# A change to a kernel

A Trainium2 kernel in Tile. Each change is traced through the code before it is run; then its result is given, and at the end why.

## The inputs

From the reference program:

~~~python
D_MODEL = 1024
BATCH = 1
SEQ = 1024
DEPTH = 1
DEC_BATCH = 1
DEC_SEQ = 64
PAST_LEN = 128
CHUNK = 64
PLE_DIM = 256
W_A = D_MODEL
N_BLOCKS_A = 16
BLOCK_A = W_A // N_BLOCKS_A
CONV_W = 4
LRU_C = 8.0
N_HEADS_B = 16
HEAD_DIM = 64
W_B = N_HEADS_B * HEAD_DIM
Q_BLOCK = 128
N_BRANCH = 2
D_IN_TOTAL = 2 * W_A + 4 * W_B + N_HEADS_B + N_BRANCH * D_MODEL
EPS = 1e-6
kernel_name = "hawk_fox_parallel_stream_step"
_drawn_inputs = setup_inputs
def setup_inputs(seed: int = 0) -> dict:
    key = jax.random.key(seed)
    ks = jax.random.split(key, 32)
    f32 = jnp.float32
    nrm = lambda k, shape, s=1.0: (jax.random.normal(k, shape, f32) * s)
    u_a = jax.random.uniform(ks[20], (DEPTH, W_A), f32, minval=0.9, maxval=0.999)
    a0 = u_a ** (1.0 / LRU_C)
    return {
        "x_prompt": nrm(ks[0], (BATCH, SEQ, D_MODEL)),
        "x_sample": nrm(ks[1], (DEC_BATCH, DEC_SEQ, D_MODEL)),
        "p_prompt": nrm(ks[2], (DEPTH, BATCH, SEQ, PLE_DIM)),
        "p_sample": nrm(ks[3], (DEPTH, DEC_BATCH, DEC_SEQ, PLE_DIM)),
        "cache_k": nrm(ks[4], (DEPTH, DEC_BATCH, PAST_LEN, N_HEADS_B, HEAD_DIM)),
        "cache_v": nrm(ks[5], (DEPTH, DEC_BATCH, PAST_LEN, N_HEADS_B, HEAD_DIM)),
        "cache_logf": jax.nn.log_sigmoid(3.0 + nrm(ks[6], (DEPTH, DEC_BATCH, PAST_LEN, N_HEADS_B))),
        "state_h": nrm(ks[7], (DEPTH, DEC_BATCH, W_A), 0.5),
        "state_conv": nrm(ks[8], (DEPTH, DEC_BATCH, CONV_W - 1, W_A)),
        "w_in": nrm(ks[9], (DEPTH, D_MODEL, D_IN_TOTAL), D_MODEL ** -0.5),
        "conv_w": nrm(ks[10], (DEPTH, CONV_W, W_A), 0.5),
        "conv_b": nrm(ks[11], (DEPTH, W_A), 0.01),
        "w_rg_a": nrm(ks[12], (DEPTH, N_BLOCKS_A, BLOCK_A, BLOCK_A), BLOCK_A ** -0.5),
        "b_rg_a": nrm(ks[13], (DEPTH, W_A), 0.01),
        "w_rg_x": nrm(ks[14], (DEPTH, N_BLOCKS_A, BLOCK_A, BLOCK_A), BLOCK_A ** -0.5),
        "b_rg_x": nrm(ks[15], (DEPTH, W_A), 0.01),
        "a_param": jnp.log(a0) - jnp.log1p(-a0),
        "b_f": 3.0 + nrm(ks[16], (DEPTH, N_HEADS_B), 0.5),
        "w_branch": nrm(ks[17], (DEPTH, N_BRANCH, W_A, D_MODEL), W_A ** -0.5),
        "w_o": nrm(ks[18], (DEPTH, D_MODEL, D_MODEL), D_MODEL ** -0.5),
        "g_pre": 1.0 + nrm(ks[19], (DEPTH, D_MODEL), 0.01),
        "g_post": 1.0 + nrm(ks[21], (DEPTH, D_MODEL), 0.01),
        "w_ple_gate": nrm(ks[22], (DEPTH, D_MODEL, D_MODEL), D_MODEL ** -0.5),
        "w_ple_proj": nrm(ks[23], (DEPTH, PLE_DIM, D_MODEL), PLE_DIM ** -0.5),
        "g_ple": 1.0 + nrm(ks[24], (DEPTH, D_MODEL), 0.01),
    }
def setup_inputs(seed=0):
    import zlib
    import numpy as np
    out = dict(_drawn_inputs(seed))
    spreads = {}
    factors = {'cache_logf': 14.419,
     'b_rg_a': 46.096,
     'b_rg_x': 42.548,
     'g_pre': 5.664,
     'g_post': 42.057,
     'g_ple': 64.0,
     'state_conv': 2.946,
     'conv_b': 5.969}
    for name, (base, spread) in spreads.items():
        noise = np.random.default_rng([zlib.crc32(name.encode()), seed]).standard_normal(out[name].shape)
        drawn = base * np.exp(spread * noise) if base else spread * noise
        out[name] = __import__('jax').numpy.asarray(drawn.astype(out[name].dtype))
    for name, factor in factors.items():
        out[name] = (out[name] * factor).astype(out[name].dtype)
    return out
~~~

## The kernel

This version passes the check below. Parts that the changes do not touch are left out, as marked.

~~~python
import heapq
from collections import deque
import concourse.bass as bass
import concourse.tile as tile
from concourse import mybir
F32 = mybir.dt.float32
F32R = mybir.dt.float32r
AF = mybir.ActivationFunctionType
ALU = mybir.AluOpType
AX = mybir.AxisListType
P = 128
D = 1024
KT = D // P
SEQ = 1024
DEC = 64
T = SEQ + DEC
NBLK = SEQ // P
PAST = 128
NH = 16
# ... lines 20 to 26 left out
CH = [(0, 364), (364, 364), (728, 360)]
# ... lines 28 to 32 left out
W_SC = 1092
# ... lines 34 to 43 left out
class Pool:
    def __init__(self, tc, **kw):
        self.guard = tc.tile_pool(**kw)
        self.pool = self.guard.__enter__()
    def tile(self, *a, **kw):
        return self.pool.tile(*a, **kw)
    def close(self):
        self.guard.__exit__(None, None, None)
def hybrid_step(tc, a, o):
# ... lines 53 to 55 left out
    def sb(name, bufs=1, side=None):
        kw = {"side": side} if side else {}
        return Pool(tc, name=name, bufs=bufs, reuse_waits="tile", **kw)
    def ps(name, bufs=1):
# ... lines 60 to 64 left out
    def sub(eng, out, in0, in1):
        return eng.tensor_tensor(out=out, in0=in0, in1=in1, op=ALU.subtract)
# ... lines 67 to 92 left out
    pool.affine_select(out=ident[:, :], in_=ident[:, :], compare_op=ALU.is_equal, fill=0.0,
# ... lines 94 to 96 left out
    for j in range(2):
        m = mask_s[j * HD:(j + 1) * HD, PAST:]
        pool.affine_select(out=m, in_=m, compare_op=ALU.is_ge, fill=NEG,
# ... lines 100 to 122 left out
    def half_log1p_exp_neg_abs(pl, x, w, name):
        e, s, q = (pl.tile([P, w], F32, name=f"{name}_{k}")[:, :] for k in "esq")
# ... lines 125 to 139 left out
    def passes(out, pairs):
        for i, ((ah, al), (bh, bl)) in enumerate(pairs):
            three(out, ah, al, bh, bl, i == 0, i == len(pairs) - 1)
    def passes_half(out, pairs):
        n = len(pairs)
        for i, (xhl, (bh, bl)) in enumerate(pairs):
            if i == 0:
                pe.matmul(out, xhl, bh, start=True, stop=False)
            pe.matmul(out[:DEC, :], xhl[:, :DEC], bl, start=False, stop=False)
            if i > 0:
                pe.matmul(out, xhl, bh, start=False, stop=(i == n - 1))
    def panel_steps(pl, wh, wl, xs, evac, chunks=CH):
        for c, (t0, n) in enumerate(chunks):
            acc = pl.tile([P, 512], F32, name="acc", tag="acc")
            for k in range(KT):
                three(acc[:, :n], wh[:, k, :], wl[:, k, :], xs[k][0][:, t0:t0 + n], xs[k][1][:, t0:t0 + n],
                      k == 0, k == KT - 1)
                if k == KT - 1:
                    evac(c, t0, n, acc[:, :n])
                yield
    def run(steps):
        for _ in steps:
            pass
    def chunk(steps):
        for _ in range(KT):
            next(steps)
    w_in = a["w_in"]
    w_br = a["w_branch"]
    order = tc.manual_schedule(engines={pe.engine})
    order.__enter__()
    wpool = sb("wpool", bufs=2)
    w_raw = wpool.tile([P, 2 * KT * P], F32, name="w_raw", bufs=1)
    raw_pair = w_raw.rearrange("p (k n) -> p k n", k=KT)
    raw_half = [w_raw[:, i * KT * P:(i + 1) * KT * P] for i in range(2)]
    def panels(src):
        return [src[..., i * P:(i + 1) * P] for i in range(2)]
    def cols(c, n=2):
        return w_in[:, c:c + n * P]
    gates = deque((cols(c + k * P), (d[k], d[k + 1])) for c, d in ((C_MA, d_ma), (C_MB, d_mb), (C_GB, d_gb))
                  for k in range(0, KT, 2))
    quads = [([cols(c + p * P)], ((t, p), (t, p + 1))) for p in range(0, NP, 2) for c, t in ((C_K, "k"), (C_Q, "q"))]
    some = [(cols(C_XA, 1), d_x0)] + [(cols(C_GA + k * P, 1), d_ga[k]) for k in GA_EARLY]
    for (s1, d1), (s2, d2) in (some[:2], some[2:]):
        quads.append(([s1, s2], (("r", d1), ("r", d2))))
    for _ in range(MORE):
        src, (d1, d2) = gates.pop()
        quads.append(([src], (("r", d1), ("r", d2))))
    gates[7] = cols(C_MB + (KT - 2) * P, 1), (d_mb[KT - 2],)
    n_gates = len(gates)
    branch_a = []
    for k in range(KT):
        branch_a += [("x", k + 1)] if k + 1 < KT else []
        branch_a += [("g", k)] if k not in GA_EARLY else []
    branch_a.insert(-1, ("f", KT - 1))
    later = deque([(cols({"x": C_XA, "g": C_GA, "f": C_MB}[t] + k * P, 1), ((t, k),)) for t, k in branch_a]
                  + [(w_br[i * D:(i + 1) * D, k * P:(k + 2) * P], ((t, k), (t, k + 1)))
                     for i, t in enumerate("ab") for k in range(0, KT, 2)])
    held_back = [True]
    n_single = [0]
    ahead = deque()
    def load_panel(dst, src, pin=lambda inst: inst):
        n = KT // 4
        for i in range(4):
            pin(sp.dma_start(dst[:, i * n:(i + 1) * n, :], src[i * n * P:(i + 1) * n * P].rearrange(
                "(k p) n -> p k n", p=P)))
    def look_ahead():
        while len(ahead) < 2:
            if held_back[0] and len(gates) <= n_gates - PLAIN // 2:
                return
            if not (gates or later):
                return
            src, tags = (gates or later)[0]
            if any(not e[3] and max(len(tags), e[4]) > 1 for e in ahead):
                return
            (gates or later).popleft()
            if len(tags) > 1:
                dst = raw_pair
                raws_ = panels(raw_pair)
            else:
                dst = raw_half[n_single[0] % 2].rearrange("p (k n) -> p k n", k=KT)
                raws_ = [dst]
                n_single[0] += 1
# ... lines 222 to 232 stand in the diff
                pool.dma_start(wl[:, :, :], raw, accum_op=ALU.add)
# ... lines 234 to 247 stand in the diff
        s = s or wpool.tile([P, GC], F32, name="st")
        copy_act(s[:, :n], z)
        act.dma_start(dst[:, t0:t0 + n], s[:, :n])
    mm = ps("mm", bufs=2)
    xpool = sb("xpool")
    XH = [xpool.tile([P, 4, T], F32R, name=f"xh{g}") for g in range(2)]
    XL = [xpool.tile([P, 4, T], F32R, name=f"xl{g}") for g in range(2)]
    xs = [(XH[k // 4][:, k % 4, :], XL[k // 4][:, k % 4, :]) for k in range(KT)]
    p1t = ps("p1t", bufs=2)
    p1v = ps("p1v", bufs=4)
    p1 = sb("p1")
    flp = sb("flp", side="right")
    fl = flp.tile([P, NBLK + 1, NH], F32, name="fl")
    lp = flp.tile([P, NH], F32, name="lp")
    bf = p1.tile([P, NH], F32, name="bf")
    x_src = [(a["x_prompt"][b * P:(b + 1) * P, :], P, b * P) for b in range(NBLK)]
    x_src.append((a["x_sample"], DEC, SEQ))
    wvh = p1.tile([P, KT, 1040], F32R, name="wvh")
    wvl = p1.tile([P, KT, 1040], F32R, name="wvl")
    wf_raw = p1.tile([P, KT, NH], F32, name="wf_raw")
    xsl = p1.tile([P, KT, P], F32R, name="xsl")
    p1x = sb("p1x")
    g_pre = p1x.tile([P, D], F32, name="g_pre")
    x_in = []
    x_nm = {}
    def load_x(b):
        src, n, _ = x_src[b]
        t = p1x.tile([P, D], F32, name="x_in", tag="x_in", bufs=2)
        sp.dma_start(t[:n, :], src)
        x_in.append(t)
    raws = {}
    def load_wv(k):
        if k in (3, 4):
            raw = raw_half[k - 3]
        else:
            raw = p1x.tile([P, D], F32, name="wv_raw", tag="wv_raw", bufs=3)
        sp.dma_start(raw[:, :], w_in[k * P:(k + 1) * P, C_V:C_V + D])
        raws[k] = raw
    def split_wv(k):
        raw = raws.pop(k)
        copy_act(wvh[:, k, :D], raw[:, :])
        sub(dve, wvl[:, k, :D], raw[:, :], f(wvh[:, k, :D]))
    def square_x(b):
        _, n, t0 = x_src[b]
        x = x_in[b]
        xn = p1x.tile([P, D], F32, name="xn", tag="xn", bufs=1)
        ss = tiny(n, "ss")
        act.activation(out=xn[:n, :], in_=x[:n, :], func=AF.Square, accum_out=ss)
        x_nm[b] = xn, ss
    def rstd_x(b):
        r = tiny(x_src[b][1], "r_r")
        rstd_of(x_nm[b][1], r, 1.0 / D)
        x_nm[b] = x_nm[b][0], r
    def scale_x(b):
        _, n, _ = x_src[b]
        x = x_in[b]
        xn, r = x_nm[b]
        for c in (slice(0, D // 2), slice(D // 2, D)):
            dve.scalar_tensor_tensor(out=xn[:n, c], in0=x[:n, c], scalar=r, in1=g_pre[:n, c],
                                     op0=ALU.mult, op1=ALU.mult)
        x_nm[b] = xn
    def norm_x(b):
        square_x(b)
        rstd_x(b)
        scale_x(b)
    def turn_x(b):
        _, n, t0 = x_src[b]
        xn = x_nm.pop(b)
        for g in range(2):
            tp = p1t.tile([P, 4, P], F32, name="tp", tag="tp")
            for j in range(4):
                k = 4 * g + j
                pe.transpose(tp[:, j, :n], xn[:n, k * P:(k + 1) * P], ident[:n, :n])
            h, l = XH[g][:, :, t0:t0 + n], XL[g][:, :, t0:t0 + n]
            copy_act(h, tp[:, :, :n])
            sub(dve, l, tp[:, :, :n], f(h))
            if n == DEC:
                pool.tensor_copy(xsl[:, 4 * g:4 * g + 4, :DEC], f(h))
                pool.tensor_copy(xsl[:, 4 * g:4 * g + 4, DEC:], f(l))
    turned = {}
# ... lines 328 to 346 left out
    def turn_diag(b):
        x, dg = x_in[b], turned[b]
        turned[b] = [p1t.tile([P, 4, P], F32, name="tp", tag="tp") for _ in range(2)]
        for k in range(KT):
            pe.matmul(turned[b][k // 4][:, k % 4, :], x[:, k * P:(k + 1) * P], dg[:, :], start=True, stop=True)
    def x_hi(b, ks):
        for k in ks:
            copy_act(xs[k][0][:, b * P:(b + 1) * P], turned[b][k // 4][:, k % 4, :], scale=gT[:, k:k + 1])
    def x_lo(b, ks):
        for k in ks:
            h, l = (t[:, b * P:(b + 1) * P] for t in xs[k])
# ... lines 358 to 370 left out
    g_p = mm.tile([P, 512], F32, name="g_p", tag="acc")
# ... lines 372 to 378 left out
    pair = [[p1v.tile([P, 512], F32, name="vacc", tag="vacc") for _ in VCH]]
    pair.append([p1v.tile([P, 512], F32, name="vacc", tag="vacc"),
                 mm.tile([P, 512], F32, name="acc", tag="acc"), mm.tile([P, 512], F32, name="acc", tag="acc")])
    def rows(b, ks):
        for k in ks:
            xh, xl = (t[:, b * P:(b + 1) * P] for t in xs[k])
            for p in (0, 2, 1):
                for c, (_, w) in enumerate(VCH):
                    wh, wl = weights(k, c)
                    pe.matmul(pair[b][c][:, :w], xl if p == 2 else xh, wl if p == 1 else wh,
# ... lines 389 to 408 left out
    for ks in (range(2, 4), range(4, KT)):
        x_hi(0, ks)
        x_lo(0, ks)
# ... lines 412 to 423 left out
    at = 0
# ... lines 425 to 430 left out
    def evac_v(b, c, acc):
        _, n, t0 = x_src[b]
# ... lines 433 to 479 left out
    for b in range(2, NBLK + 1):
        _, n, t0 = x_src[b]
        for c, (_, w) in enumerate(VCH):
            acc = p1v.tile([P, 512], F32, name="vacc", tag="vacc")
            if b < NBLK:
                passes(acc[:, :w], [((xs[k][0][:, t0:t0 + P], xs[k][1][:, t0:t0 + P]), weights(k, c))
# ... lines 486 to 500 left out
        if b == 4:
# ... lines 502 to 508 left out
            for i, t in enumerate(blk(0, 1)):
                sp.dma_start(d_b12[i], f(t))
        elif b == 5:
# ... lines 512 to 515 left out
        if b == NBLK - 2:
            look_ahead()
            split_next(dve)
        elif b == NBLK - 1:
            plain_1 = panel()
# ... lines 521 to 526 left out
    def gate_panel(tag, w, room=lambda c: None):
        return panel_steps(mm, *w, xs, lambda c, t0, n, z: spill(tag[1], t0, n, z, room(c)))
# ... lines 529 to 534 left out
    def split_pair(i, raws_, got):
        a1, a2 = raws_
        a11, a12, a21, a22 = a1[:, :4, :], a1[:, 4:, :], a2[:, :4, :], a2[:, 4:, :]
        def split(pl, names, parts, bufs):
            n = 4 * len(names)
            sfx = "" if pl is wpool else str(n)
            wh = pl.tile([P, n, P], F32R, name="wh" + sfx, tag="wh" + sfx, bufs=bufs)
            wl = pl.tile([P, n, P], F32R, name="wl" + sfx, tag="wl" + sfx, bufs=bufs)
            for i_, x in enumerate(parts):
                ks_ = slice(4 * i_, 4 * i_ + x.shape[1])
                copy_act(wh[:, ks_, :], x)
                sub(dve, wl[:, ks_, :], x, f(wh[:, ks_, :]))
            for i_, name in enumerate(names):
                got[name] = wh[:, 4 * i_:4 * i_ + 4, :], wl[:, 4 * i_:4 * i_ + 4, :]
# ... lines 549 to 554 left out
        split(wpool, ("a11", "a12"), [a1[:, :, :]], 2)
        yield
        split(sp_, ("s2", "s3"), [s2, a21], 1)
        yield
        split(wpool, ("s1", "a22"), [s1, a22], 2)
        yield
        split(sp_, ("s4",), [s4], 1)
# ... lines 562 to 565 left out
    chunk(steps)
# ... lines 567 to 570 left out
    chunk(steps)
    split_half(ra, T2, 1)
    plain_2 = panel()
# ... lines 574 to 583 left out
    pairs.append(load_pair(1))
# ... lines 585 to 587 left out
    chunk(steps)
    next(first_split)
    chunk(steps)
# ... lines 591 to 598 left out
    def running_sums():
        tri = p1b.tile([P, P], F32, name="tri")
        pool.memset(tri[:, :], 1.0)
        pool.affine_select(out=tri[:, :], in_=tri[:, :], compare_op=ALU.is_ge, fill=0.0,
# ... lines 603 to 616 left out
        s_p = mm.tile([P, 512], F32, name="cum_p", tag="acc")
# ... lines 618 to 629 left out
        cs = p1b.tile([P, 2, NH], F32, name="cs")
        dve.tensor_copy(cs[:, 0, :], cs_p)
        dve.tensor_copy(cs[:DEC, 1, :], cs_p2[:DEC, :])
        yield
        yield
        for b in range(NBLK):
            ct = mm.tile([P, 512], F32, name="ct", tag="acc")[:NH, :P]
# ... lines 637 to 645 left out
        cs_t = mm.tile([P, 512], F32, name="cs_t", tag="acc")
        pe.transpose(cs_t[:NH, :PAST], cs[:, 0, :], ident[:, :])
        pe.transpose(cs_t[:NH, PAST:PAST + DEC], cs[:DEC, 1, :], ident[:DEC, :DEC])
# ... lines 649 to 677 left out
    def product(acc, a, b, first):
        (ah, al), (bh, bl) = a, b
        for k in range(4):
            for p, (l, r) in enumerate(((ah, bh), (ah, bl), (al, bh))):
                for c in range(2):
                    pe.matmul(acc[:, c, :CW], l[:, k, :], r[:, k, c * CW:(c + 1) * CW],
                              start=(first and k == 0 and p == 0), stop=(k == 3 and p == 2),
                              skip_group_check=not first)
    def keys_out(p, ss, c0, t0, blocks):
        cols = slice(p * P, (p + 2) * P)
        tp = mm.tile([P, 512], F32, name="tpk", tag="acc")
        c = c0
        for i, n in enumerate(blocks):
            for j, s in enumerate(ss):
                pe.transpose(tp[:n, (2 * i + j) * P:(2 * i + j + 1) * P], s[:, c:c + n], ident[:, :])
            c += n
        for i, n in enumerate(blocks):
            n_st[0] += 1
            st = (wpool.tile([P, GC], F32, name="st") if n_st[0] % 3 else
# ... lines 697 to 702 left out
    def put(kind, arg, z, in1, h):
# ... lines 704 to 722 left out
        if kind == "k":
            kept[arg, h] = s
            p = arg - arg % 2
            if (p, h) in kept and (p + 1, h) in kept:
                ss = [kept.pop((p + j, h)) for j in range(2)]
                c = 0
                for blocks in ((P, P), (P, P), (HT - 4 * P,)) if h == 0 else ((P, P), (P, SEQ - HT - 3 * P), (DEC,)):
                    owed.append((n_prod[0] + 1, lambda c=c, blocks=blocks: keys_out(p, ss, c, h * HT + c, blocks)))
                    c += sum(blocks)
    def seven(i, w, ahead_, last):
# ... lines 733 to 740 left out
        def part(name):
            return sp_.tile([P, 2, CW], F32, name=name, tag=name, bufs=1)[:, :, :]
# ... lines 743 to 747 left out
        p1 = part("p1_")
# ... lines 749 to 752 left out
        u2 = part("u2_")
        dve.tensor_tensor(out=u2, in0=zb, in1=p1, op=ALU.add)
        tcc, zc = bank()
        if last:
            mul(tcc, w["s1"], T1, True)
            for j, t in enumerate(blk(0, 1)):
# ... lines 759 to 763 left out
        u3 = part("u3_")
# ... lines 765 to 776 left out
    for i in range(len(quads)):
        nxt, w_nxt = None, {}
        last = i + 1 == len(quads)
        if not last:
            if i + 2 < len(quads):
                pairs.append(load_pair(i + 2))
# ... lines 783 to 791 left out
    first_fill = panel()
# ... lines 793 to 809 left out
    pool.affine_select(out=mask[:, SEQ - P:], in_=mask[:, SEQ - P:], compare_op=ALU.is_ge, fill=NEG,
                       base=0, pattern=[[-1, P]], channel_multiplier=1)
    LS = PAST + DEC
# ... lines 813 to 820 left out
    pool.affine_select(out=rows[:, :HD], in_=rows[:, :HD], compare_op=ALU.is_ge, fill=0.0,
                       base=3, pattern=[[0, HD]], channel_multiplier=-1)
    pool.affine_select(out=rows[:, HD:P], in_=rows[:, HD:P], compare_op=ALU.is_ge, fill=0.0,
# ... lines 824 to 837 left out
    def book(engine, at, ns, do=None):
# ... lines 839 to 868 left out
    def book_split():
        if ahead and ahead[0][2] is None:
            e = ahead[0]
            raw = e[1]
            wh = wpool.tile([P, KT, P], F32R, name="wh")
            wl = wpool.tile([P, KT, P], F32R, name="wl")
            e[2] = wh, wl
            def low():
                sub(dve, wl[:, :, :], raw, f(wh[:, :, :]))
                e[3] = True
                look_ahead()
            at = book("A", now[0] + 5000.0, A_W, lambda: copy_act(wh[:, :, :], raw))
            book("D", at, D_W, low)
    def filler():
        left = deque()
        nxt = first_fill
        while True:
# ... lines 886 to 890 left out
            (_, dst), w = nxt
            nxt = None
            book_split()
            def evac(c, t0, n, z, dst=dst):
# ... lines 895 to 897 left out
                left.append(book("A", now[0] + 497.0 + HOP_PE, A_ST, do))
            for _ in panel_steps(mm, *w, xs, evac):
# ... lines 900 to 920 left out
    def load_sample(p):
# ... lines 922 to 928 left out
        t["ks"] = [p2.tile([P, LS], F32R, name=f"ks{i}", tag=f"ks{i}", bufs=1) for i in "hl"]
        for i in range(2):
            sp.dma_start(f(t["ks"][i][:, PAST:]), d_k[i, p][:, SEQ:])
# ... lines 932 to 938 left out
        at = book("D", now[0] + HOP_PE, per(D_MAX, n), lambda: dve.tensor_tensor_reduce(
            out=s[:, :n], in0=s[:, :n], in1=m, scale=-1.0, scalar=-NEG, op0=ALU.add, op1=ALU.min, accum_out=nm))
        free = book("A", at, per(A_EXP, n), lambda: act.activation(
            out=pr[:, :n], in_=s[:, :n], func=AF.Exp, scale=-1.0, bias=nm, accum_out=sm))
        at = book("D", free, D_INV, lambda: dve.reciprocal(out=sm, in_=sm))
# ... lines 944 to 963 left out
    def turn(u, g, q2, pr):
# ... lines 965 to 975 left out
        for i, (kb, par) in enumerate(blocks):
# ... lines 977 to 981 left out
        at = book("A", now[0] + HOP_PE, per(A_HI, 512 - o0), high)
# ... lines 983 to 989 left out
    def values(u, g, h, q2):
# ... lines 991 to 996 left out
        for j in range(2):
# ... lines 998 to 1001 left out
            tc.declare_no_dep(pe.matmul(pv[:, :256], v, th[:, c], start=False, stop=(g == q2 and j == 1)).ins, high.ins,
                              reason="ordered through the low part")
# ... lines 1004 to 1008 left out
        def join():
            dve.tensor_tensor(out=y[:, :], in0=pv[:HD, :256], in1=lo[:, :], op=ALU.add)
            y_left.append((d_y[h // 2][(h % 2) * HD:(h % 2 + 1) * HD, q2 * 256:(q2 + 1) * 256], y))
            leave(1)
        at = book("A", now[0] + HOP_PE, A_LO, lambda: copy_act(lo[:, :], pv[HD:, :256]))
        v_free.popleft()
        v_free.append(book("D", at, D_Y, join))
    def sample_keys(p):
# ... lines 1017 to 1020 left out
        kh, kl = (x[:, :PAST] for x in t["ks"])
        at = book("A", now[0] + HOP_PE, per(A_HI, P), lambda: copy_act(kh, tp[:, :P]))
        return book("D", at, per(D_LO, P), lambda: sub(dve, kl, tp[:, :P], f(kh)))
    def sample_scores(p):
        t = smp[p]
        s = p2s.tile([P, 512], F32, name="s1", tag="s1")
        three(s[:, :LS], *(x[:, :] for x in qs + t["ks"]), True, False)
# ... lines 1028 to 1039 left out
        at = book("A", now[0] + HOP_PE, per(A_HI, P), lambda: copy_act(pt[:, 0, :], tp[:, :P]))
        return book("A", at - HOP, per(A_HI, P), lambda: copy_act(pt[:DEC, 1, :], tp[:DEC, P:2 * P]))
    def sample_values(p):
# ... lines 1043 to 1048 left out
        at = now[0] + HOP_PE
        for j in range(2):
            js = slice(j * HD, (j + 1) * HD)
            at = book("D", at, D_YS, lambda js=js: dve.tensor_copy(ys[js, :], pv[js, js]))
        book("D", at, 0.0, lambda: sp.dma_start(d_y[p][:, SEQ:], ys[:, :]))
        v_free.popleft()
        v_free.append(at)
# ... lines 1056 to 1059 left out
    for u, (h, q2) in enumerate(units):
        p = h // 2
        if u % UP == 0:
            t_q.append(("sk", p, 0))
# ... lines 1064 to 1067 left out
        if u % UP == 1:
            s_q.append(("ss", p, 0))
        if u % UP == 2:
            t_q.append(("st", p, 0))
            v_q.append(("sv", p, 0))
# ... lines 1073 to 1079 left out
    last_t = {u: ("t", u, q2) for u, (h, q2) in enumerate(units)}
# ... lines 1081 to 1102 left out
    def go(step):
        kind, x, i = step
        if kind == "s":
# ... lines 1106 to 1109 left out
            prs.setdefault(x, []).append(pr)
# ... lines 1111 to 1113 left out
            elif x % 4 == 3 and i == 1:
                load_head(h + 2)
        elif kind == "ss":
            s_free["s1"], due[step] = sample_scores(x)
        elif kind == "v":
# ... lines 1119 to 1122 left out
        elif kind == "sv":
# ... lines 1124 to 1126 left out
        else:
# ... lines 1128 to 1133 left out
            t_free.append(due[step])
# ... lines 1135 to 1141 left out
    fill = filler()
    while s_q or t_q or v_q:
        catch_up()
        times = [(i, ready(q[0])) for i, q in enumerate((s_q, t_q, v_q)) if q]
        times = [(i, at) for i, at in times if at is not None]
        best = next((i for i, at in times if at + SLACK <= now[0]), None)
        if best is None:
            if next(fill, False):
# ... lines 1150 to 1154 left out
    while next(fill, False):
# ... lines 1156 to 1163 left out
    mm.close()
    mm = ps("mm8", bufs=8)
    ypool = sb("ypool", side="right")
    ya = [tuple(ypool.tile([P, T], F32R, name=f"ya{i}{k}") for i in "hl") for k in range(5)]
    def shared(n, dt, name):
        return ypool.tile([P, T if n == "sg" else W_SC], dt, name=name, tag=f"{n}_e", bufs=1)
    lent = {n: shared(n, F32, f"{n}_e") for n in ("sg", "q", "u", "e", "x", "r")}
    p3 = sb("p3")
# ... lines 1172 to 1175 left out
    def room(name, k):
        if k in lent_k:
            return lent[name][:, :]
        return p3.tile([P, T if name == "sg" else W_SC], F32, name=name)[:, :]
    def recur_in(k):
        raw = wpool.tile([P, GC], F32, name="st")[:, :2 * P].rearrange("p (i n) -> p i n", i=2)
        gh = p3.tile([P, 2, P], F32R, name="g_h")
        gl = p3.tile([P, 2, P], F32R, name="g_l")
        pool.memset(raw[:, :, :], 0.0)
        for i, name in enumerate(("w_rg_a", "w_rg_x")):
# ... lines 1186 to 1188 left out
        xp = p3.tile([P, W_SC + 3], F32, name="xp")
        pool.memset(xp[:, 0:3], 0.0)
        pool.memset(xp[:, W_SC + 2:W_SC + 3], 0.0)
# ... lines 1192 to 1198 left out
        def evac(c, t0, n, z):
# ... lines 1200 to 1203 left out
        tag, w = panel()
        assert tag == ("x", k)
        return panel_steps(mm, *w, xs, evac)
    mixed = {}
    def convolve(k):
# ... lines 1209 to 1211 left out
        pool.tensor_copy(fin[:, 3:6, k], xp[:, W_SC - 1:W_SC + 2])
        u = room("u", k)
        dve.tensor_scalar(out=u, in0=xp[:, 0:W_SC], scalar1=cv(V_CW, k), scalar2=cv(V_CB, k),
                          op0=ALU.mult, op1=ALU.add)
        for tap in range(1, 4):
            dve.scalar_tensor_tensor(out=u, in0=xp[:, tap:tap + W_SC], scalar=cv(V_CW + tap * KT, k),
# ... lines 1218 to 1220 left out
    def split_u(k):
        u = us[k]
        uh = p3.tile([P, W_SC], F32R, name="uh")
        ul = p3.tile([P, W_SC], F32R, name="ul", tag="ul")
        copy_act(uh[:, :], u)
        sub(dve, ul[:, :], u, f(uh[:, :]))
        us[k] = u, uh, ul
    def gate(k):
        (u, uh, ul), (gh, gl) = us.pop(k), gws.pop(k)
        x, r = room("x", k), room("r", k)
        for i, dst, bias in ((1, x, V_BX), (0, r, V_BA)):
            for c in range(3):
                cs_ = slice(c * GC, (c + 1) * GC)
                acc = mm.tile([P, 512], F32, name="gacc", tag="acc")
                three(acc[:, :GC], gh[:, i, :], gl[:, i, :], uh[:, cs_], ul[:, cs_], True, True)
                act.activation(out=dst[:, cs_], in_=acc[:, :GC], func=AF.Sigmoid, bias=cv(bias, k))
        sig[k] = x, r
        mixed[k] = u
    def mix_u(k):
        x, u = sig[k][0], mixed.pop(k)
        dve.tensor_tensor(out=x, in0=x, in1=u, op=ALU.mult)
    def decay(k):
        x, r = sig[k]
        col = slice(k, k + 1)
        e = room("e", k)
        act.activation(out=e, in_=r, func=AF.Exp, scale=nsp8[:, col])
        act.activation(out=r, in_=r, func=AF.Tanh, scale=sp4[:, col])
        eq[k] = e
    def decay_a(k):
        e, t = eq[k], sig[k][1]
        q = room("q", k)
        dve.scalar_tensor_tensor(out=q, in0=e, scalar=1.0, in1=t, op0=ALU.add, op1=ALU.mult)
        dve.tensor_scalar(out=q, in0=q, scalar1=-1.0, scalar2=1.0, op0=ALU.mult, op1=ALU.add)
        dve.memset(q[:, SEQ:SEQ + 3], 0.0)
        eq[k] = e, q
    def set_sigmoid():
        act.activation(out=warm[:, :], in_=warm[:, :], func=AF.Sigmoid)
    def root(k):
        r = sig[k][1]
        act.activation(out=r, in_=r, func=AF.Sqrt)
    def state_in(k):
        (x, r), (e, q) = sig[k], eq[k]
        dve.scalar_tensor_tensor(out=r, in0=e, scalar=1.0, in1=r, op0=ALU.add, op1=ALU.mult)
        dve.tensor_tensor(out=x, in0=x, in1=r, op=ALU.mult)
        dve.tensor_copy(x[:, SEQ + 2:SEQ + 3], cv(V_H0, k))
    def scan(k):
        col = slice(k, k + 1)
        (x, r), (e, q) = sig.pop(k), eq.pop(k)
        dve.tensor_tensor_scan(out=e, data0=q, data1=x, initial=0.0, op0=ALU.mult, op1=ALU.add)
        pool.tensor_copy(fin[:, 6, col], e[:, SEQ - 1:SEQ])
        pool.tensor_copy(fin[:, 7, col], e[:, W_SC - 2:W_SC - 1])
        states[k] = r, e
    def state(k):
        state_in(k)
        scan(k)
    def output(k):
        sg, (r, e) = silus.pop(k), states.pop(k)
        if k == 5:
            y = p3.tile([P, W_SC + 3], F32, name="xp")[:, :W_SC]
        elif k == 7:
            y = room("r", 0)
        else:
            y = r if k in lent_k else sg
        outs[k] = y
        dve.tensor_tensor(out=y[:, :SEQ], in0=e[:, :SEQ], in1=sg[:, :SEQ], op=ALU.mult)
        dve.tensor_tensor(out=y[:, SEQ:T], in0=e[:, SEQ + 3:SEQ + 3 + DEC], in1=sg[:, SEQ:T], op=ALU.mult)
    def split_y(k):
        y = outs.pop(k)[:, :T]
        copy_act(ya[k][0][:, :T], y)
        sub(dve, ya[k][1][:, :T], y, f(ya[k][0][:, :T]))
    def own_gate(k):
        sg = silus[k] = room("sg", k)
        def evac(c, t0, n, z):
            c_ = slice(t0, t0 + n)
            act.activation(out=sg[:, c_], in_=z, func=AF.Sigmoid)
            dve.tensor_tensor(out=sg[:, c_], in0=z, in1=sg[:, c_], op=ALU.mult)
        if k in GA_EARLY:
            sp.dma_start(sg[:, :T], d_ga[k])
            return None
        tag, w = panel()
        assert tag == ("g", k)
        return panel_steps(mm, *w, xs, evac)
    def early_gate(k):
        sg = silus[k]
        s = room("q", 0)
# ... lines 1306 to 1318 stand in the diff
                if evac:
                    evac(c, t0, n, self.accs[c][:, :n])
    seq = tc.manual_schedule(engines={act.engine, dve.engine})
    seq.__enter__()
    recur_in(0)
    xa = recur_in(1)
    convolve(0)
    split_u(0)
    run(xa)
    for k in range(0, KT - 2, 2):
        for n in range(k, min(k + 2, 4)):
            copy_weights(n)
        ga = own_gate(k)
        if k == 0:
            chunk(ga)
        gate(k)
        convolve(k + 1)
        mix_u(k)
        if k:
            early_gate(k - 1)
        if k:
            split_y(k - 2)
            chunk(ga)
        split_u(k + 1)
        chunk(ga)
        if k:
            state(k - 1)
            output(k - 1)
        run(ga)
        own_gate(k + 1)
        xa = recur_in(k + 2)
        chunk(xa)
        chunk(xa)
        if k:
            split_y(k - 1)
        run(xa)
        gate(k + 1)
        convolve(k + 2)
        mix_u(k + 1)
        decay(k)
        xa = recur_in(k + 3)
        split_u(k + 2)
        decay_a(k)
        chunk(xa)
        decay(k + 1)
        decay_a(k + 1)
        chunk(xa)
        root(k)
        root(k + 1)
        set_sigmoid()
        state(k)
        output(k)
        run(xa)
    k = KT - 2
    ga = own_gate(k)
    gate(k)
    convolve(k + 1)
    mix_u(k)
    split_u(k + 1)
    split_y(k - 2)
    chunk(ga)
    chunk(ga)
    state(k - 1)
    run(ga)
# ... lines 1383 to 1391 stand in the diff
    decay(k)
    decay_a(k)
# ... lines 1394 to 1406 stand in the diff
    scan(k + 1)
    output(k + 1)
    ya.append((shared('x', F32R, 'yah6'), shared('q', F32R, 'yal6')))
    split_y(6)
    ya.append((shared('e', F32R, 'yah7'), shared('sg', F32R, 'yal7')))
# ... lines 1412 to 1422 stand in the diff
    yb = [tuple(ybpool.tile([P, T], F32R, name=f"yb{i}{k}") for i in "hl") for k in range(KT)]
    p4 = sb("p4", bufs=2)
    def branch_b(k):
        t = p4.tile([P, T], F32, name="yb_in")
        z = p4.tile([P, T], F32, name="gb_in")
        s = p4.tile([P, T], F32, name="gb_s", bufs=1)
        sp.dma_start(t[:, :], d_y[k])
        sp.dma_start(z[:, :], d_gb[k])
        act.activation(out=s[:, :], in_=z[:, :], func=AF.Sigmoid)
        pool.tensor_tensor(out=t[:, :], in0=t[:, :], in1=z[:, :], op=ALU.mult)
        dve.tensor_tensor(out=t[:, :], in0=t[:, :], in1=s[:, :], op=ALU.mult)
        h, l = yb[k]
        copy_act(h[:, :], t[:, :])
        sub(dve, l[:, :], t[:, :], f(h[:, :]))
    def gate_in(pl, src):
        g = pl.tile([P, T], F32, name="gate", tag="gate", bufs=2)
        sp.dma_start(g[:, :], src)
        act.activation(out=g[:, :], in_=g[:, :], func=AF.Sigmoid)
        return g
    g_next = gate_in(p4, d_ma[0])
    for of in range(KT):
        g = g_next
        if of + 1 < KT:
            g_next = gate_in(p4, d_ma[of + 1])
        def evac_a(c, t0, n, z):
            s = wpool.tile([P, GC], F32, name="st")
            dve.tensor_tensor(out=s[:, :n], in0=z, in1=g[:, t0:t0 + n], op=ALU.mult)
# ... lines 1450 to 1455 stand in the diff
            run(panel_steps(mm, *w, ya, evac_a))
        branch_b(of)
        if of == 2:
            ft_p = mm.tile([P, 512], F32, name="ft_p", tag="acc")
            pe.transpose(ft_p[:64, :P], fin.rearrange("p s k -> p (s k)"), ident[:, :])
            ft = p4.tile([64, P], F32, name="ft", bufs=1)
            dve.tensor_copy(ft[:, :], ft_p[:64, :P])
            at = 0
            for name, n in (("conv_prompt", 24), ("conv_sample", 24), ("h_prompt", 8), ("h_sample", 8)):
                sp.dma_start(o[name], ft[at:at + n, :])
                at += n
    p4.close()
    ypool.close()
    PAIRS = NBLK // 2
    d_t = dram.tile([3, P, 4 * NW], F32, name="d_t")
    def slot(pl, i):
        return tuple(pl.tile([P, 4, NW], F32R, name=f"sl{i}{c}")[:, :, :] for c in "hl")
    late = sb("late", side="right")
    X = [slot(late, i) for i in range(3)]
    mx = [late.tile([P, KT, 2 * P], F32, name=f"mx{p}") for p in range(PAIRS)]
    mx_s = late.tile([P, KT, DEC], F32, name="mx_s")
    ring = sb("ring", bufs=4, side="right")
    p5 = sb("p5")
    def held_w(i, j):
        return d_w[2 * i + j].rearrange("p (k n) -> p k n", k=4)
    def stored(i):
        return d_t[i].rearrange("p (k n) -> p k n", k=4)
    def split_slot(s):
        h, l = s
        for ks in (slice(0, 2), slice(2, 4)):
            copy_act(h[:, ks, :], f(l[:, ks, :]))
            sub(dve, l[:, ks, :], f(l[:, ks, :]), f(h[:, ks, :]))
    def form(x):
        h = ring.tile([P, 4, P], F32R, name="ah", tag="ah")[:, :, :]
        l = ring.tile([P, 4, P], F32R, name="al", tag="al")[:, :, :]
        copy_act(h, x)
        sub(dve, l, x, f(h))
        return h, l
    def prepare(step):
        (b11h, b11l), (t1h, t1l), (b21h, b21l) = X
        if step == 0:
            for dst, i, j in ((b11l, 0, 0), (t1l, 0, 1), (b11h, 1, 1), (b21l, 1, 0)):
                sp.dma_start(f(dst), held_w(i, j))
        elif 2 <= step < 6:
            k = step - 2
            b11, b12, b22, b21 = (f(t)[:, k, :] for t in (b11l, t1l, b11h, b21l))
            t3, t1, t2 = (p5.tile([P, NW], F32, name="scr", tag="scr", bufs=3)[:, :] for _ in range(3))
            sub(dve, t3, b22, b12)
            sp.dma_start(stored(1)[:, k, :], t3)
            sub(dve, t1, b12, b11)
            sub(dve, t2, b22, t1)
            sp.dma_start(stored(0)[:, k, :], t2)
            copy_act(t1h[:, k, :], t1)
            sub(dve, t1l[:, k, :], t1, f(t1h[:, k, :]))
            sub(dve, t1, b21, t2)
            sp.dma_start(stored(2)[:, k, :], t1)
        elif step == 6:
            split_slot(X[0])
            split_slot(X[2])
    def places(of, t0, n):
        for p in range(PAIRS + 1):
            lo, hi = max(t0, 2 * P * p), min(t0 + n, 2 * P * (p + 1))
            if lo < hi:
                yield lo - t0, hi - t0, (mx[p] if p < PAIRS else mx_s)[:, of, lo - 2 * P * p:hi - 2 * P * p]
    wanted = deque((of, c) for of in range(KT) for c in range(len(CH)))
    gated = deque()
    def gate_ahead():
        while wanted and len(gated) < 2:
            of, c = wanted.popleft()
            t0, n = CH[c]
            g = p5.tile([P, GC], F32, name="gate", tag="gate", bufs=2)
            m = p5.tile([P, GC], F32, name="ma_in", tag="ma_in", bufs=2)
            sp.dma_start(g[:, :n], d_mb[of][:, t0:t0 + n])
            sp.dma_start(m[:, :n], d_mix[of][:, t0:t0 + n])
            act.activation(out=g[:, :n], in_=g[:, :n], func=AF.Sigmoid)
            gated.append((g, m))
    gate_ahead()
    for of in range(KT):
        def evac_b(c, t0, n, z):
            g, m = gated.popleft()
            s = wpool.tile([P, GC], F32, name="st")
            dve.tensor_tensor(out=s[:, :n], in0=z, in1=g[:, :n], op=ALU.mult)
            for lo, hi, dst in places(of, t0, n):
                dve.tensor_tensor(out=dst, in0=s[:, lo:hi], in1=m[:, lo:hi], op=ALU.add)
            gate_ahead()
        tag, w = panel()
        assert tag == ("b", of)
        prepare(of)
        run(panel_steps(mm, *w, yb, evac_b))
    p5.close()
    ybpool.close()
    wpool.close()
    mm.close()
# ... lines 1549 to 1563 left out
    def tmp(name, bufs=1):
# ... lines 1565 to 1571 left out
    for i, name in enumerate(("T2", "T3", "T4")):
# ... lines 1573 to 1589 left out
    def times(acc, a_, b_, first):
        (ah, al), (bh, bl) = a_, b_
        for k in range(4):
            for i, (l, r) in enumerate(((ah, bh), (ah, bl), (al, bh))):
                pe.matmul(acc, l[:, k, :], r[:, k, :], start=(first and k == 0 and i == 0),
                          stop=(k == 3 and i == 2), skip_group_check=not first)
    def times_half(acc, x, b_, first):
        bh, bl = b_
        n = bh.shape[1]
        for k in range(n):
            two = [(acc[:DEC, :], x[:, k, :DEC], bl[:, k, :]), (acc, x[:, k, :], bh[:, k, :])]
            if first and k == 0:
                two.reverse()
            for i, (out, l, r) in enumerate(two):
                pe.matmul(out, l, r, start=(first and k == 0 and i == 0),
                          stop=(k == n - 1 and i == 1), skip_group_check=not first)
# ... lines 1606 to 1619 left out
    class Pair:
        def __init__(self, p):
            self.p, self.forms, self.ready = p, seven_forms(p), deque()
            self.acc = {}
        def make(self):
            self.ready.append(next(self.forms))
        def step(self, i):
            key = {0: "a", 1: "c", 2: "a", 3: "b", 4: "d", 5: "e", 6: "c"}[i]
            first = key not in self.acc
            if first:
                self.acc[key] = bank()
            times(self.acc[key], self.ready.popleft(), W[ORDER[i]], first)
# ... lines 1632 to 1639 left out
        def drain(self, i):
# ... lines 1641 to 1644 left out
            elif i == 2:
                self.put(0, 0, acc["a"], None)
            elif i == 3:
                self.u2 = tmp("u2")
                dve.tensor_tensor(out=self.u2, in0=acc["b"], in1=self.p1, op=ALU.add)
            elif i == 4:
# ... lines 1651 to 1653 left out
            elif i == 5:
                self.put(1, 0, acc["e"], self.u3)
            elif i == 6:
                self.put(0, 1, acc["c"], self.u2)
    mxs = sc.tile([P, KT, P], F32R, name="mxs")
    def split_sample():
        for i in range(2):
            ks = slice(4 * i, 4 * i + 4)
            copy_act(mxs[:, ks, :DEC], mx_s[:, ks, :])
            sub(dve, mxs[:, ks, DEC:], mx_s[:, ks, :], f(mxs[:, ks, :DEC]))
# ... lines 1664 to 1669 left out
    def load_res(b):
        src, n, _ = x_src[b]
# ... lines 1672 to 1682 left out
    def load_pin(b):
        _, n, t0 = x_src[b]
        pin = pins[b] = hpool.tile([P, PLE], F32, name="pe_in", tag="pe_in", bufs=2)
        sp.dma_start(pin[:n, :], a["p_prompt"][t0:t0 + n, :] if b < NBLK else a["p_sample"])
    def turn_h(b, pl=None):
# ... lines 1688 to 1693 left out
        for g in range(3):
            ks_ = range(4 * g, min(4 * g + 4, 10))
            tp = bank().rearrange("p (k n) -> p k n", k=4)
            for i, k in enumerate(ks_):
# ... lines 1698 to 1706 left out
    def quarter(s, q):
        wh, wl = (t.rearrange("p k n -> p (k n)").rearrange("p (k n) -> p k n", k=KT) for t in s)
        for i in range(2):
# ... lines 1710 to 1713 left out
            copy_act(wh[:, ks_, :], raw)
            sub(dve, wl[:, ks_, :], raw, f(wh[:, ks_, :]))
        return wh, wl
# ... lines 1717 to 1728 left out
    for at, (q, i) in enumerate(steps6):
# ... lines 1730 to 1732 left out
        owed6.append((q, i))
        for q_, i_ in list(owed6):
            if i_ != 2 or made[0] > max(j for j, s in enumerate(steps6) if s[0] is q_ and s[1] == 4):
# ... lines 1736 to 1739 left out
        elif at == 2:
            split_slot(W["T3"])
        elif at == 4:
            split_slot(W["T4"])
        elif at == 6:
            split_slot(W["B22"])
        elif at == 8:
            split_sample()
        elif at == 12:
            load_res(0)
        elif at == 16:
# ... lines 1751 to 1753 left out
        elif at == 20:
# ... lines 1755 to 1758 left out
        elif at == 21:
            wg.append(quarter(W["B11"], 0))
# ... lines 1761 to 1766 left out
        elif at == 22:
# ... lines 1768 to 1770 left out
            wg.append(quarter(W["T1"], 1))
        elif at == 23:
            wg.append(quarter(W["B21"], 2))
        elif at == 25:
            wg.append(quarter(W["T2"], 3))
        elif at == 26:
# ... lines 1777 to 1780 left out
    p7_.append(p7)
# ... lines 1782 to 1792 left out
    mm = bank_pool
    def product(b, acc, k0, pairs):
        th, tl = ops[b]
        _, n, _ = x_src[b]
        if n == P:
            passes(acc, [((th[:, k0 + k, :], tl[:, k0 + k, :]), w) for k, w in enumerate(pairs)])
            return acc
        passes_half(acc, [(th[:, k0 + k, :], w) for k, w in enumerate(pairs)])
# ... lines 1801 to 1804 left out
    def gate_q(b, ple, q):
        n = x_src[b][1]
        acc = mm.tile([P, 512], F32, name="acc7", tag="q")
        z = product(b, acc[:, :QW], 0, [(wg[q][0][:, k, :], wg[q][1][:, k, :]) for k in range(KT)])
        act.activation(out=ple[:n, q * QW:(q + 1) * QW], in_=z[:n, :], func=AF.Sigmoid)
    def proj_q(b, ple, q):
        n = x_src[b][1]
        qc = slice(q * QW, (q + 1) * QW)
        acc = mm.tile([P, 512], F32, name="acc7p", tag="q")
        z = product(b, acc[:, :QW], KT, [(wph[:, k, qc], wpl[:, k, qc]) for k in range(2)])
        return lambda: dve.tensor_tensor(out=ple[:n, qc], in0=z[:n, :], in1=ple[:n, qc], op=ALU.mult)
    def y_out(b):
        _, n, t0 = x_src[b]
# ... lines 1818 to 1831 left out
    for i7, b in enumerate(B7[:-1]):
        ples[i7] = p7.tile([P, D], F32, name="ple")
        for q in range(NQ):
# ... lines 1835 to 1837 left out
            elif q == 1:
# ... lines 1839 to 1892 left out
def kernel(**inputs):
# ... lines 1894 to 1902 left out
    for name, shape, _ in _OUTS:
# ... lines 1904 to 1907 left out
    return tuple(_np.asarray(r.results[0][f"out_{name}"]).reshape(shape) for name, _, shape in _OUTS)
~~~

## The check

Each version is built for the chip and then run in the instruction-level simulator with its race detector on. The run must end, and the outputs must be finite and agree with the reference within bounds. A version can fail by a data race, a semaphore race, a deadlock, NaN or inf, wrong values, a read of memory that it has not written, or a refusal by the build. The simulator fills memory that was never written with NaN and refuses most reads of bytes that still belong to an earlier tile. Tile gives a tile its slot at its first write; tiles of one tag take their slots in the order in which the code first writes them, while other ready work may be reordered; a deadlock over slots is found when the kernel is built. The race detector takes semaphore waits and drains, with what follows from them, as order. Queue order serves between TensorE's matmuls and transposes, except in the row-tile case below; on another engine it does not order a compute instruction's write after an earlier compute instruction's read, whatever the distance. It also counts as data races, when nothing orders them, two engines on one PSUM bank and 32-partition quadrant, reads included; two matmuls from different row tiles of one tiling mode into one bank and quadrant; and two Pool instructions in which different Q7 cores both read or both write the same 16 partitions, the cores being counted from each operand's start partition. A wait on an engine's compute instruction covers its earlier compute instructions. Most reads of SBUF or PSUM bytes last written under another tensor's name are refused, padding included.

## Change 1, to the kernel above

~~~diff
--- before.py
+++ after.py
@@ -222,11 +222,10 @@
             load_panel(dst, src, tc.keep_in_program_order)
             for tag, raw in zip(tags, raws_):
                 ahead.append([tag if isinstance(tag, tuple) else ("r", tag), raw, None, False, len(tags)])
-    def split_next(eng):
+    def split_next(eng, rooms=None):
         if ahead and ahead[0][2] is None:
             raw = ahead[0][1]
-            wh = wpool.tile([P, KT, P], F32R, name="wh")
-            wl = wpool.tile([P, KT, P], F32R, name="wl")
+            wh, wl = rooms or (wpool.tile([P, KT, P], F32R, name=n) for n in ("wh", "wl"))
             copy_act(wh[:, :, :], raw)
             if ahead[0][0][0] in "xgf":
                 copy_act(wl[:, :, :], f(wh[:, :, :]), -1.0)
@@ -234,14 +233,15 @@
             else:
                 sub(eng, wl[:, :, :], raw, f(wh[:, :, :]))
             ahead[0][2:4] = (wh, wl), True
-    def panel(eng=None):
+    def panel(eng=None, rooms=None, split=True):
         look_ahead()
         if not ahead:
             return None
         split_next(eng or dve)
         tag, _, w, *_ = ahead.popleft()
         look_ahead()
-        split_next(eng or dve)
+        if split:
+            split_next(eng or dve, rooms)
         look_ahead()
         return tag, w
     def spill(dst, t0, n, z, s=None):
@@ -1306,13 +1306,16 @@
         act.activation(out=s[:, :T], in_=sg, func=AF.Sigmoid)
         dve.tensor_tensor(out=sg, in0=s[:, :T], in1=sg, op=ALU.mult)
     class Held:
-        def __init__(self, want, xs):
-            got, self.w = panel()
+        def __init__(self, want, xs, **kw):
+            got, self.w = panel(**kw)
             assert got == want
             self.xs = xs
-            self.accs = [mm.tile([P, 512], F32, name="held", tag="acc") for _ in CH]
-        def part(self, ks, evac=None):
-            for c, (t0, n) in enumerate(CH):
+            self.accs = {}
+        def part(self, ks, evac=None, cs=range(len(CH))):
+            for c in cs:
+                t0, n = CH[c]
+                if c not in self.accs:
+                    self.accs[c] = mm.tile([P, 512], F32, name="held", tag="acc")
                 for k in ks:
                     three(self.accs[c][:, :n], self.w[0][:, k, :], self.w[1][:, k, :],
                           self.xs[k][0][:, t0:t0 + n], self.xs[k][1][:, t0:t0 + n], k == 0, k == KT - 1)
@@ -1383,9 +1386,9 @@
     tag, w = panel()
     assert tag == ("f", KT - 1)
     fill = panel_steps(mm, *w, xs, lambda c, t0, n, z: spill(d_mb[KT - 1], t0, n, z))
+    chunk(fill)
     early_gate(k - 1)
     output(k - 1)
-    chunk(fill)
     gate(k + 1)
     run(fill)
     ga = own_gate(k + 1)
@@ -1394,13 +1397,16 @@
     decay(k + 1)
     decay_a(k + 1)
     mix_u(k + 1)
-    first = [Held(("a", 0), ya)]
+    rooms = [p3.tile([P, W_SC], F32R, name=n, tag=n)[:, :D].rearrange("p (k n) -> p k n", k=KT) for n in ("uh", "ul")]
+    first = [Held(("a", 0), ya, rooms=rooms)]
     root(k)
     root(k + 1)
     set_sigmoid()
     state(k)
     output(k)
     run(ga)
+    first.append(Held(("a", 1), ya))
+    first.append(Held(("a", 2), ya, split=False))
     state_in(k + 1)
     ya.append((shared('u', F32R, 'yah5'), shared('r', F32R, 'yal5')))
     split_y(5)
@@ -1412,11 +1418,12 @@
     split_y(7)
     seq.__exit__(None, None, None)
     first[0].part(range(5))
-    first.append(Held(("a", 1), ya))
     first[1].part(range(5))
+    first[2].part(range(5), cs=(0, 1))
     for i in (5, 6):
-        for h in first:
+        for h in first[:2]:
             h.part([i])
+        first[2].part([i], cs=(0, 1))
     p3.close()
     xpool.close()
     ybpool = sb("ybpool")
@@ -1450,6 +1457,11 @@
             sp.dma_start(d_mix[of][:, t0:t0 + n], s[:, :n])
         if of < 2:
             first[of].part([KT - 1], evac_a)
+            if of == 0:
+                split_next(dve)
+        elif of == 2:
+            first[2].part([KT - 1], evac_a, (0, 1))
+            first[2].part(range(KT), evac_a, (2,))
         else:
             tag, w = panel()
             assert tag == ("a", of)
~~~

### Trace

1. The diff, in order.
 - `split_next` gains `rooms`, which replace the `wh`/`wl` tiles of `wpool`.
 - `panel` passes `rooms` to the second split, and `split=False` skips that split.
 - `Held` takes banks of tag `acc` at first use, and `part` gains a chunk list `cs`.
 - `chunk(fill)` moves ahead of `early_gate`/`output`.
 - `rooms` are p3 tiles of tags `uh` and `ul`, viewed as [128, 8, 128]. Held a1 and a2 are built after `run(ga)`.
 - Eight banks are filled before `p3.close()`.
 - At of=0 there is an extra `split_next`, and of=2 finishes a2.

2. The panel order comes from `branch_a`. Three of the four sources in `some` are early gates, and `own_gate(k+1)` is not iterated for odd k below 7, so the early gates are 1, 3 and 5. The tail of `later` is g6, f7, g7, (a0,a1), (a2,a3), and so on. At panel g7, g7 is already split, so `look_ahead` loads the pair a0, a1. Panel g7 then pops g7 and splits a0 into `wpool`.

3. `Held(("a",0), rooms=rooms)`: `ahead` is [a0, a1]. The first `split_next` finds a0 split and does nothing. After the pop, `look_ahead` stops because a1 is unsplit with e[4]=2. The second split writes a1 into `rooms`. The final `look_ahead` loads a2, a3 over `raw_pair`, ordered behind the reads of the split by the tile's tracked accesses. The tag asserts as a0.

4. Is the room large enough and legal? W_SC is 1092 and D is 1024, so `[:, :D]` holds 8 x 128 elements. The dtype is F32R, as for the old `wh`. `copy_act` and DVE `sub` write SBUF, and the matmul slices `[:, k, :]` are contiguous. All 1024 columns are written before `part` reads them, and the last 68 are never read. The name `n` equals the tag, the same tag as in `split_u`.

5. Is the earlier `uh`/`ul` still live? Its last tile is from `split_u(7)`, read by the matmuls of `gate(7)`, which stands before `own_gate(7)`. Those matmuls wait on nothing later, so the slot becomes free. No later `split_u` exists.

6. `wpool` slots (two): f7 ends at `run(fill)`, and a0 takes its slot while g7 holds the other. a1 no longer needs a slot. `Held(("a",1))` pops a1 and splits a2 into g7's slot, after `run(ga)` in program order. `Held(("a",2), split=False)` pops a2 and leaves a3 unsplit, and `look_ahead` returns at the unsplit pair. At of=0, after the last a0 matmul, `split_next(dve)` puts a3 into a0's slot. At of=3, `panel()` first loads a4, a5 and pops a3 (the assert holds). It then splits a4 into a2's slot, whose last reader was at of=2. No slot wait is circular.

7. PSUM: `mm8` has eight slots. a0 takes 3, a1 takes 3, and a2 takes chunks 0 and 1, making 8. All of them are written after the gate and panel accumulators, whose evacuations are already queued and do not depend on these banks. Steps k=5 and 6 reuse the entries in `self.accs`. At of=0 three banks finish and are evacuated. At of=1 three more finish. At of=2 two finish, then chunk 2 takes a freed bank. `ft_p` follows with banks free.

8. Accumulation: every chunk sees k=0..4, 5, 6, 7 once, with start at k=0 and stop at k=7. Chunk 2 of a2 runs `range(KT)` in one call. `evac` is called once after the k loop, so d_mix[2] receives all three ranges (364, 364, 360). `evac_a` at of=2 closes over the gate of 2. Different accumulators occupy different banks, so no start flag clears another group's bits.

9. `chunk(fill)` moved: its `spill` evacuation uses `st` and `d_mb`. `early_gate` and `output` use `q`, `silus` and `states`, which are disjoint. Only the order on PE, ACT and DVE shifts. f7's panel was split beforehand, so PE has its weights.

10. `p3.close()` against a1's weights: `first[1].part([KT - 1], evac_a)` at of=1 reads `rooms` after p3 is closed. `ybpool` needs 16 x 4352 = 69,632 bytes, exactly the freed `xpool` (4 x 4 x 1088 x 4 = 69,632), but `p4` then probably falls on p3's bytes. Can `yb_in`, `gb_in` or `gate` overwrite k=7 of a1 before it is read?

11. A tile's release depends on all its accessors. The unchanged kernel exercises this for tags: a1's `wh` was written, in trace order, before `run(ga)` traced the readers of the slot it took over. If the same rule covers a closed pool, a p4 tile over `uh` waits for a1's k=7 matmuls. The Trainium skill does not say whether closing a pool forbids later use of its tiles, and no printed line shows it.

12. Would such a wait close a cycle? A p4 `gate` over `uh` would hold up `evac_a` of of=0. PE's next matmuls after the k=6 ones are a0 k=7 into banks already held, then a1 k=7, also into held banks. Neither needs an evacuation, a p4 tile or the SP queue. Their `ya[7]` comes from `split_y(7)`, before the close. a1 k=7 therefore finishes, the release follows, and p4 proceeds. The split of a3 waits only on a0's matmuls. No deadlock arises here.

13. The race view of the same bytes: a p4 write over `uh` is a DMA or an ACT/DVE/Pool write behind a semaphore wait on the matmul, if the release holds it. Without that wait it would be a foreign read or a race. That outcome would need the release to be issued at the close, ignoring the accessor at of=1.

14. Weighing: slots, banks, tags, asserts and start flags all close. The riskiest new access is a1's k=7 read of `rooms` after `p3.close()`. It closes on the release depending on all accessors, with `first[of].part([KT - 1], evac_a)` free of any wait on p4. A builder refusal, or a read of another tile's bytes, remains a substantial risk. The forecast is a narrow pass.

Verdict before the run: it passes the check (chance of passing: 52 in 100).

### Result

The version passed the check. It also gave the right result on a Trainium2 chip.

## Why change 1 passed

A near version deadlocked:

~~~text
DeadlockException: Deadlock detected!
Tile wh_12382 (needed by I-12384, InstActivation from kernel.py::64) is waiting for a slot of tag 'wh' (without tag= or offset=, a tile's tag is its name) of pool 'wpool' (bufs=2); all of that tag's slots are held by wh_12261, wh_12297.
If the tiles on a line above must be live at the same time, raise bufs= for their tag or give some of them another tag.
  line 1914, in kernel: with tile.TileContext(nc) as tc:
~~~

From that version to this one:

~~~diff
--- before.py
+++ after.py
@@ -234,5 +234,5 @@
                 sub(eng, wl[:, :, :], raw, f(wh[:, :, :]))
             ahead[0][2:4] = (wh, wl), True
-    def panel(eng=None, rooms=None):
+    def panel(eng=None, rooms=None, split=True):
         look_ahead()
         if not ahead:
@@ -241,5 +241,6 @@
         tag, _, w, *_ = ahead.popleft()
         look_ahead()
-        split_next(eng or dve, rooms)
+        if split:
+            split_next(eng or dve, rooms)
         look_ahead()
         return tag, w
@@ -1306,6 +1307,6 @@
         dve.tensor_tensor(out=sg, in0=s[:, :T], in1=sg, op=ALU.mult)
     class Held:
-        def __init__(self, want, xs, rooms=None):
-            got, self.w = panel(rooms=rooms)
+        def __init__(self, want, xs, **kw):
+            got, self.w = panel(**kw)
             assert got == want
             self.xs = xs
@@ -1398,5 +1399,5 @@
     mix_u(k + 1)
     rooms = [p3.tile([P, W_SC], F32R, name=n, tag=n)[:, :D].rearrange("p (k n) -> p k n", k=KT) for n in ("uh", "ul")]
-    first = [Held(("a", 0), ya, rooms)]
+    first = [Held(("a", 0), ya, rooms=rooms)]
     root(k)
     root(k + 1)
@@ -1404,7 +1405,7 @@
     state(k)
     output(k)
+    run(ga)
     first.append(Held(("a", 1), ya))
-    run(ga)
-    first.append(Held(("a", 2), ya))
+    first.append(Held(("a", 2), ya, split=False))
     state_in(k + 1)
     ya.append((shared('u', F32R, 'yah5'), shared('r', F32R, 'yal5')))
@@ -1457,4 +1458,6 @@
         if of < 2:
             first[of].part([KT - 1], evac_a)
+            if of == 0:
+                split_next(dve)
         elif of == 2:
             first[2].part([KT - 1], evac_a, (0, 1))
~~~

The easiest place to break is `wpool`, whose `wh` tag has two slots. When a2 is taken, a0 and a2 hold both, and a1 lies in `rooms`. a0's weights stay live until `first[of].part([KT - 1], evac_a)` at of=0. Those matmuls need `ya[7]`, made by `split_y(7)`, whose ACT copy is traced later inside `manual_schedule(engines={act.engine, dve.engine})`.

In the near version `Held(("a", 2), ya)` also split a3. Its `copy_act` into `wh` stood on ACT before `split_y(5)` and `split_y(7)`: the copy waited for a0's slot, a0's last matmul waited for `split_y(7)`, and that waited behind the copy. The message says `wh_12382` waits while `wh_12261` and `wh_12297` hold both slots. By their ids these are a3, a0 and a2: from `wh_12297` to `wh_12382` are 85 ids, which have room for the 72 matmuls of `run(ga)` between the splits of a2 and a3, while the 36 from `wh_12261` to `wh_12297` have not.

`split=False` removes that early split. `if of == 0: split_next(dve)` makes it after a0's last matmuls and after `seq.__exit__`. The two-slot limit comes from the message and the code; the pinned order comes from the code. The message does not show that moving `run(ga)` was needed (not run alone).

The trace in hindsight. Step 6 decided it: a3 stays unsplit until a0's slot frees, so "No slot wait is circular" holds. It did not say that an earlier split would deadlock behind `split_y` on ACT.

Step 2 is false: "At panel g7, g7 is already split, so `look_ahead` loads the pair a0, a1". The last `look_ahead` of panel f7, after g7's split, loads it. Step 9 is false: "Only the order on PE, ACT and DVE shifts". `early_gate` and `output` put nothing on PE, and the spill of f7's first chunk puts nothing on DVE, so only the ACT order shifts. Step 12 is false: "The split of a3 waits only on a0's matmuls"; its copy also needs the DMA into `raw_pair`.

Steps 10 and 11 rested on guesses about p4's placement and the release of a closed pool. The pass settles that reading `rooms` after `p3.close()` is accepted by build and simulator; whether p4 overlaps those bytes stays unknown. The chip run gave the right result.

To carry over. When a change prepares weights earlier under a pinned engine order, check that the slot's last reader does not need an instruction traced later on that same engine.
